# A change to a kernel

A Trainium2 kernel in Tile. Each change is traced through the code before it is run; then its result is given, and at the end why.

## The inputs

From the reference program:

~~~python
D_MODEL = 1024
BATCH = 1
SEQ = 512
DEPTH = 2
HEAD_DIM = 64
ROPE_THETA = 10000.0
NORM_EPS = 1e-6
D_FF = 4 * D_MODEL
Q_BLOCK = 128
A_HEADS = D_MODEL // (2 * HEAD_DIM)
IDX_HEADS = 4
DSA_TOPK = 256
B_HEADS = D_MODEL // (2 * HEAD_DIM)
B_KV_GROUPS = 2
CMP_BLOCK = 32
CMP_STRIDE = 16
CMP_HIDDEN = 256
SLC_BLOCK = 64
SLC_TOPN = 16
WINDOW = 512
C_HEADS = D_MODEL // (2 * HEAD_DIM)
EVEN_SPLITS = (A_HEADS * HEAD_DIM, HEAD_DIM, HEAD_DIM, IDX_HEADS * HEAD_DIM, HEAD_DIM, IDX_HEADS, B_HEADS * HEAD_DIM, 6 * B_KV_GROUPS * HEAD_DIM, 3 * B_HEADS)
EVEN_IN = sum(EVEN_SPLITS)
EVEN_MIX = (A_HEADS + B_HEADS) * HEAD_DIM
ODD_MIX = C_HEADS * 2 * HEAD_DIM
ODD_IN = 3 * ODD_MIX
DEPTH_2 = 1
GRID_W = 64
N_META = 16
EPS = 1e-6
NA_HEADS = 8
NA_HEAD_DIM = 64
NA_WIDTH = NA_HEADS * NA_HEAD_DIM
NA_WIN_H = 8
NA_WIN_W = 16
HG_HEADS = 4
HG_DK = 128
HG_DV = 128
HG_KDIM = HG_HEADS * HG_DK
HG_VDIM = HG_HEADS * HG_DV
HG_CHUNK = 16
D_FF_2 = 4 * D_MODEL
IN_COLS = sum(IN_SPLIT)
def setup_inputs(seed=0):
    out = dict(first_inputs(seed))
    for name, value in second_inputs(seed + 1).items():
        if name != "x":
            out[name + "_2"] = value
    return out
def setup_inputs(seed=0):
    import zlib
    import numpy as np
    out = dict(_drawn_inputs(seed))
    spreads = {}
    factors = {'even_cmp_pe': 7.324,
     'odd_lambda': 8.0,
     'hg_norm_2': 3.653,
     'na_rpb_2': 8.0,
     'hg_lb_logits_2': 5.391}
    for name, (base, spread) in spreads.items():
        noise = np.random.default_rng([zlib.crc32(name.encode()), seed]).standard_normal(out[name].shape)
        drawn = base * np.exp(spread * noise) if base else spread * noise
        out[name] = jnp.asarray(drawn.astype(out[name].dtype))
    for name, factor in factors.items():
        out[name] = (out[name] * factor).astype(out[name].dtype)
    return out
~~~

## The kernel

This version passes the check below. Parts that the changes do not touch are left out, as marked.

~~~python
import math
from collections import deque
from contextlib import ExitStack
import numpy as np
import concourse.bass as bass
import concourse.tile as tile
from concourse import mybir
from concourse._compat import with_exitstack
F32 = mybir.dt.float32
F32R = mybir.dt.float32r
I32 = mybir.dt.int32
AF = mybir.ActivationFunctionType
ALU = mybir.AluOpType
AX = mybir.AxisListType
P = 128
D = 1024
T = 512
KT = D // P
TT = T // P
# ... lines 20 to 24 left out
class View:
# ... lines 26 to 33 left out
    def rearrange(self, *a, **k):
        return View(self.ap.rearrange(*a, **k), self.own)
    def unsqueeze(self, *a):
        return View(self.ap.unsqueeze(*a), self.own)
    def to_broadcast(self, *a):
        return View(self.ap.to_broadcast(*a), self.own)
# ... lines 40 to 46 left out
class Slots:
# ... lines 48 to 50 left out
    def get(self):
        assert self.free, f"no free slot in {self.name}"
        i = self.free.popleft()
        return View(self.tiles[i], Own(self, i))
class Engine:
    def __init__(self, eng):
        self.eng = eng
# ... lines 58 to 68 left out
class Net:
    def __init__(self, ctx, tc, a, out, dbg=None):
# ... lines 71 to 75 left out
        self.const = pool("const")
        ps = pool("psum", space=bass.MemoryType.PSUM)
# ... lines 78 to 85 left out
        self.res = [self.const.tile([P, T], F32, name=f"res{k}") for k in range(KT)]
        self.sums = [self.const.tile([P, T], F32, name=f"sums{k}") for k in range(2)]
        self.weng = self.nc.vector
    def psum(self, **n):
        assert all(len(p.free) == len(p.tiles) for p in self.pools), [p.name for p in self.pools]
        assert sum(n.values()) <= 8
        self.pools, i = [], 0
        for name, c in n.items():
            self.pools.append(Slots(name, self.banks[i:i + c]))
            setattr(self, name, self.pools[-1])
            i += c
    def phase(self, n32, nr):
        self.end()
        self.heap, self.heapr = self.part(n32, nr)
    def inner(self, n32, nr):
        self.close(1)
        self.heap_in, self.heapr_in = self.part(n32, nr)
    def part(self, n32, nr):
        stack = ExitStack()
        pool = stack.enter_context(self.tc.tile_pool(name="part", bufs=1))
# ... lines 106 to 117 left out
    def slot(self, dt=F32, keep=False):
        if dt == F32R:
            heaps = self.heapr_in, self.heapr, self.core
        else:
            heaps = (self.heap,) if keep else (self.heap_in, self.heap)
        t = next((h for h in heaps if h.free), heaps[-1]).get()
        return t if dt in (F32, F32R) else t.bitcast(dt)
    def tiny(self, n=8, dt=F32):
        t = self.small.get()[:, :n]
        return t if dt == F32 else t.bitcast(dt)
    def merge(self, *streams, first=False):
        live = [[0, n, g] for g, n in streams]
        lead = live[0]
        while live and (lead in live or not first):
            s = min(live, key=lambda x: (x[0] + 1) / x[1])
            try:
                next(s[2])
# ... lines 135 to 140 stand in the diff
                pass
    def split(self, h, l, src, eng=None):
        self.nc.scalar.copy(h, src)
        (eng or self.nc.vector).tensor_tensor(l, src, h.bitcast(F32), op=ALU.subtract)
    def rsqrt(self, dst, v, n):
        nc = self.nc
        i = self.tiny(n, I32)
        b = self.tiny(n)
        nc.vector.tensor_scalar(i, v.bitcast(I32), 1, None, op0=ALU.logical_shift_right)
        nc.vector.tensor_scalar(dst.bitcast(I32), i, -1, 1597463007, op0=ALU.mult, op1=ALU.add)
        for _ in range(3):
            nc.vector.tensor_tensor(b, dst, dst, op=ALU.mult)
            nc.vector.scalar_tensor_tensor(b, b, -0.5, v, op0=ALU.mult, op1=ALU.mult)
            nc.vector.scalar_tensor_tensor(dst, b, 1.5, dst, op0=ALU.add, op1=ALU.mult)
    def mm3(self, ps, lh, ll, rh, rl, start, stop):
        te = self.nc.tensor
        te.matmul(ps, lh, rh, start=start, stop=False)
        te.matmul(ps, lh, rl, start=False, stop=False)
        te.matmul(ps, ll, rh, start=False, stop=stop)
    def wunit(self, src, split=True):
        raw = self.raw.get()
        self.nc.sync.dma_start(raw, src)
        if not split:
            return raw
        h = self.wsp.get()
# ... lines 166 to 172 stand in the diff
        for u in us:
            ps = [self.mm.get() for _ in range(2)]
            mw, mev = meta(u) if meta else (0, None)
            pm = self.mt.get() if mw else None
            for hf in hfs:
                wh, wl = self.wunit(units[u, hf])
                if before and u == us[0]:
                    before(hf)
                for s in range(2):
                    for k in range(4 * hf, 4 * hf + 4):
                        c = (k % 4) * 256 + s * P
                        self.mm3(ps[s], wh[:, c:c + P], wl[:, c:c + P], xh[k], xl[k], k == k0, k == k1)
# ... lines 185 to 190 stand in the diff
            for s in range(2):
                evac(2 * u + s, ps[s])
                ps[s] = None
            if mw:
# ... lines 195 to 201 stand in the diff
        for u in us:
            ps = [self.mm.get() for _ in range(2)]
            mw, mev = meta(u) if meta else (0, None)
            pm = self.mt.get() if mw else None
            for hf in hfs:
                wh, wl = self.wunit(units[u, hf])
                if before and u == us[0]:
                    before(hf)
                for k in range(4 * hf, 4 * hf + 4):
                    w = slice((k % 4) * 256, (k % 4) * 256 + 256)
                    for i in range(TT):
                        t = slice(i * P, (i + 1) * P)
                        o = ps[i // 2][:, (i % 2) * 256:(i % 2) * 256 + 256]
                        self.mm3(o, xh[k][:, t], xl[k][:, t], wh[:, w], wl[:, w],
                                 k == 0 and i % 2 == 0, k == last and i % 2 == 1)
                o = None
# ... lines 218 to 223 stand in the diff
            for i in range(TT):
                evac(u, i, ps[i // 2][:, (i % 2) * 256:(i % 2) * 256 + 256])
                if i % 2:
# ... lines 227 to 231 left out
    def meta_mm(self, ps, wh, wl, hf, hfs):
        n = ps.shape[1]
        for k in range(4 * hf, 4 * hf + 4):
            m, c = self.metas[:, k], (k % 4) * 256
            self.nc.tensor.matmul(ps, m, wh[:, c:c + n], start=k == 4 * hfs[0], stop=False)
            self.nc.tensor.matmul(ps, m, wl[:, c:c + n], start=False, stop=k == 4 * hfs[-1] + 3)
    def gain(self, gi):
        return self.gains[:, gi * KT:(gi + 1) * KT]
    def scaled(self, g, ks, xh, xl):
        nc = self.nc
        for k in ks:
            h, l = self.core.get(), self.core.get()
            nc.scalar.activation(h, self.res[k], AF.Copy, scale=g[:, k:k + 1])
            nc.vector.scalar_tensor_tensor(l, self.res[k], g[:, k:k + 1], h.bitcast(F32), op0=ALU.mult,
                                           op1=ALU.subtract)
            xh.append(h)
            xl.append(l)
# ... lines 249 to 257 left out
    def token_mean(self, of=0, eps=EPS):
        nc = self.nc
        ps = self.tr.get()
# ... lines 261 to 265 left out
    def token_rsqrt(self):
        v, r4 = self.token_mean(), self.tiny(TT)
        self.rsqrt(r4, v, TT)
        return r4
    def norm_scales(self):
        r4 = self.token_rsqrt()
# ... lines 272 to 274 left out
    def spread(self, r4):
        ps = self.tr.get()
        for i in range(TT):
            self.nc.tensor.matmul(ps[:, i * P:(i + 1) * P], r4[:, i:i + 1].to_broadcast([P, P]), self.ident,
                                  start=True, stop=True)
        return ps
    def replicate(self, r4, keep=False):
        nc = self.nc
        ps = self.spread(r4)
        R = self.slot(keep=keep)
        nc.scalar.copy(R, ps)
        return R
    def add_res(self, c, ps):
        self.nc.vector.tensor_tensor(self.res[c], ps, self.res[c], op=ALU.add)
    def last_res(self, c, ps):
        self.add_res(c, ps)
# ... lines 291 to 297 stand in the diff
        def stats():
            R[0] = self.replicate(self.token_rsqrt())
        for fc in range(4):
            uh, ul = [None] * 8, [None] * 8
            def evac(c, ps):
# ... lines 303 to 305 left out
                nc.vector.scalar_tensor_tensor(r, ps, 0.0, R[0], op0=ALU.max, op1=ALU.mult)
                nc.scalar.activation(q, r, AF.Square)
                uh[c] = self.slot(F32R)
                ul[c] = self.slot(F32R)
                self.split(uh[c], ul[c], q)
# ... lines 311 to 317 stand in the diff
        live = []
        while jobs or live:
            if jobs:
                live.append((jobs.popleft(), {}))
            gens = []
            for st, d in live:
                f, n, t0, t1 = st.pop(0)
                gens.append([t0, (t1 - t0) / n, f(d)])
            while gens:
                g = min(gens, key=lambda x: x[0])
                g[0] += g[1]
                try:
                    next(g[2])
                    yield
                except StopIteration:
                    gens.remove(g)
            live = [x for x in live if x[0]]
    def stages(self, first, middle, last, na=4):
        return [(first, na, 0.0, 0.6), (middle, 3, 0.3, 1.0), (last, 4, 0.1, 1.0)]
    def rope(self, y, n, i, dst, dup=False):
        nc = self.nc
        C = self.rope_c[:, i * 32:(i + 1) * 32]
        S = self.rope_s[:, i * 32:(i + 1) * 32]
# ... lines 341 to 344 left out
        yv = v(y)
        nc.vector.tensor_tensor(v(t1), yv, C.unsqueeze(1).unsqueeze(1).to_broadcast([P, n, 2, 32]), op=ALU.mult)
# ... lines 347 to 353 left out
    def transposes(self, srcs, pool):
        ps = pool.get()
        for i, s in enumerate(srcs):
            self.nc.tensor.transpose(ps[:, i * P:(i + 1) * P], s, self.ident)
        return ps
    def q_stacks(self, srcs, pool):
        nc = self.nc
        ps = self.transposes(srcs, pool)
# ... lines 362 to 368 left out
        ps = self.transposes(srcs, pool)
# ... lines 370 to 375 left out
        ps = self.sc.get()
# ... lines 377 to 380 left out
    def softmax_e(self, ps, i, e, bias=None):
# ... lines 382 to 430 left out
    def start(self):
        nc, a, c = self.nc, self.a, self.const
        self.psum(mm=4, sc=2, tr=2)
# ... lines 434 to 438 left out
        self.ident = c.tile([P, P], F32, name="ident")
        nc.gpsimd.memset(self.ident, 0.0)
        nc.gpsimd.affine_select(self.ident, self.ident, pattern=[[-1, P]], compare_op=ALU.not_equal, fill=1.0,
                                base=0, channel_multiplier=1)
# ... lines 443 to 446 left out
        self.causal = c.tile([P, T], F32, name="causal")
        nc.gpsimd.memset(self.causal, 0.0)
        last = self.causal[:, T - P:]
        nc.gpsimd.affine_select(last, last, pattern=[[-1, P]], compare_op=ALU.is_ge, fill=BIG,
                                base=0, channel_multiplier=1)
    def tables(self):
        self.pp = self.const.tile([P, 32], F32, name="pp")
        self.nc.sync.dma_start(self.pp, self.a["pp"])
        for n in ("rope_c", "rope_s", "rope_ns"):
            t = self.const.tile([P, TT * 32], F32, name=n)
            self.nc.sync.dma_start(t, self.a[n])
            setattr(self, n, t)
# ... lines 459 to 465 stand in the diff
            for k in range(4 * hf, 4 * hf + 4):
                nc.sync.dma_start(self.res[k], a["x"][:, k])
            self.scaled(self.gain(0), range(4 * hf, 4 * hf + 4), xh, xl)
        def after():
            self.weng = nc.gpsimd
            self.tables()
            for k in range(KT):
                self.tally(k)
            r4[:] = self.norm_scales()
        gates = self.slot()[:, :96].rearrange("p (i h) -> p i h", h=24)
        wi = self.tiny(16).rearrange("p (i h) -> p i h", h=4)
# ... lines 477 to 485 left out
        def evac(u, i, ps):
            if u == 0:
                if i % 2 == 0:
                    qi4[i // 2] = self.slot()
                dst = qi4[i // 2][:, (i % 2) * 256:(i % 2) * 256 + 256]
# ... lines 491 to 525 left out
        self.run(self.proj_b(W, xh, xl, evac, us=range(0, 2), before=before, after=after))
# ... lines 527 to 532 left out
        sel, qa, qb = [None], [], []
        cmp, ks, kw = {}, [], []
        def dense():
            yield from self.proj_b(W, xh, xl, evac, us=range(3, 5))
            yield from self.proj_b(W, xh, xl, heads_evac(qb, 7), us=range(7, 9))
            yield from self.proj_b(W, xh, xl, heads_evac(qa, 5), us=range(5, 7))
            xh.clear()
            xl.clear()
# ... lines 541 to 555 left out
        self.merge((self.proj_b(W, xh, xl, evac, us=(2,)), 3), (best, 8), first=True)
        side = side()
        self.merge((dense(), 18), (side, 18), (best, 44), first=True)
        self.run(side)
        self.psum(sc=4, tr=2, ob=2)
# ... lines 561 to 568 left out
        def dsa(h):
            def first(d):
# ... lines 571 to 585 left out
        ob, cq, pct = {}, {}, [None] * 2
        def group(g):
            def first(d):
# ... lines 589 to 598 left out
        def nsa(h, br):
            g = h // 4
            def first(d):
# ... lines 602 to 632 left out
        self.psum(mm=2, sc=3, tr=2, ob=1)
        self.merge((self.pipeline([dsa(h) for h in range(8)]), 90),
                   (self.proj_a(a["even_out"], oh, ol, self.add_res, hfs=(1,)), 8))
        qas.clear()
        qa.clear()
        sel = ka = va = None
# ... lines 639 to 671 left out
    def cmp_probs(self, d, g, cq, cmp, gates):
        nc = self.nc
        st = self.slot()
# ... lines 675 to 713 left out
    def compress(self, cmp, b, src, vmask, pe, w2):
# ... lines 715 to 728 left out
        src = None
# ... lines 730 to 747 left out
        tp = self.mm.get()
# ... lines 749 to 756 left out
        tp = t = x = u = None
        yield
        ps = self.mm.get()
        if b == 0:
# ... lines 761 to 765 left out
            kv = kc[:, :128].rearrange("p (g a c) -> p g a c", a=2, c=32)
# ... lines 767 to 769 left out
        else:
# ... lines 771 to 775 left out
            for g in range(2):
                t = self.slot()[:, :256]
                nc.vector.tensor_tensor(t.rearrange("p (h d) -> p h d", d=64),
                                        ps[:, g * 64:g * 64 + 64].unsqueeze(1).to_broadcast([P, 4, 64]),
                                        vmask.unsqueeze(2).to_broadcast([P, 4, 64]), op=ALU.mult)
                v = self.slot(F32R)
                self.split(v[:, :256], v[:, 256:], t)
                cmp["v"].append((v[:, :256], v[:, 256:]))
                t = v = None
        ps = kc = kv = pv = None
        yield
# ... lines 787 to 795 stand in the diff
            r4[:] = self.norm_scales()
            lam = self.slot()
            nc.sync.dma_start(lam[:, :256], a["lam"])
            lv = lam[:, :256].rearrange("p (a b d) -> p a b d", b=2, d=64)
            pr = lam[:, 256:384].rearrange("p (a d) -> p a d", d=64)
            nc.vector.tensor_tensor(pr, lv[:, :, 0], lv[:, :, 1], op=ALU.mult)
            lt = self.tiny(8)
            nc.vector.tensor_reduce(lt[:, :2], pr, op=ALU.add, axis=AX.X)
            nc.scalar.activation(lt[:, 2:4], lt[:, :2], AF.Exp)
            nc.vector.tensor_tensor(lt[:, 4:5], lt[:, 3:4], lt[:, 2:3], op=ALU.subtract)
            nc.vector.tensor_scalar(nlam, lt[:, 4:5], -LAMBDA_INIT, None, op0=ALU.add)
            nc.vector.tensor_scalar(sg, self.pp[:, 0:1], 1.0 - LAMBDA_INIT, None, op0=ALU.mult)
        oh, ol = [None] * 8, [None] * 8
        def proj(g, st, **kw):
            q, kd, v = st["q"], st["k"], st["v"]
            def evac(u, i, ps):
                y = self.slot()
                nc.scalar.activation(y[:, :256], ps, AF.Copy, scale=r4[u < 4][:, i:i + 1])
                if u < 4:
                    if i % 2 == 0:
                        q.append(self.slot())
                    self.rope(y[:, :256], 4, i, q[i // 2][:, (i % 2) * 256:(i % 2) * 256 + 256])
                elif u < 8:
                    kd.append(self.slot())
                    self.rope(y[:, :256], 4, i, kd[i], dup=True)
                else:
                    t = self.slot(F32R)
                    self.split(t[:, :256], t[:, 256:], y[:, :256], nc.gpsimd)
                    v.append(t)
            yield from self.proj_b(W, xh, xl, evac, us=(4 + g, g), **kw)
            done[0] = g + 1
            yield from self.proj_b(W, xh, xl, evac, us=(8 + g,))
        def job(g, h, st, of):
            def first(d):
# ... lines 830 to 852 left out
            def last(d):
# ... lines 854 to 861 left out
                if h == 1:
                    st.clear()
            def norm(d):
                rep = self.head_rsqrt(of, 1.0 / P)
                yield
                for s in range(2):
                    n = self.slot()
                    nc.vector.scalar_tensor_tensor(n, of[s], sg, rep(s), op0=ALU.mult, op1=ALU.mult)
                    of[s] = None
                    c = 2 * g + s
                    oh[c], ol[c] = self.slot(F32R), self.slot(F32R)
                    self.split(oh[c], ol[c], n)
                    yield
            return self.stages(first, self.p_transposes, last, 6) + ([(norm, 3, 0.2, 1.0)] if h else [])
# ... lines 876 to 882 stand in the diff
            xh.clear()
            xl.clear()
        den = dense()
        heads = self.pipeline([job(g, h, sts[g], ofs[g]) for g in range(4) for h in range(2)])
        self.merge((den, 27), (heads, 88), first=True)
        while oh[3] is None:
            next(heads)
        self.merge((heads, 28), (self.proj_a(a["odd_out"], oh, ol, self.add_res, hfs=(0,)), 8))
        self.run(self.proj_a(a["odd_out"], oh, ol, self.last_res, hfs=(1,)))
    def head_rsqrt(self, tiles, scale):
        nc = self.nc
        n = len(tiles)
        ps = self.tr.get()
        for h, f in enumerate(tiles):
            sq = self.slot()
            nc.scalar.activation(sq, f, AF.Square)
            for i in range(TT):
                c = h * TT + i
                nc.tensor.matmul(ps[:, c:c + 1], sq[:, i * P:(i + 1) * P], self.ones, start=True, stop=True)
        v = self.tiny(n * TT)
        nc.vector.tensor_scalar(v, ps[:, :n * TT], scale, EPS, op0=ALU.mult, op1=ALU.add)
        r = self.tiny(n * TT)
        self.rsqrt(r, v, n * TT)
        def rep(h):
            R = self.tr.get()
            for i in range(TT):
                c = h * TT + i
                nc.tensor.matmul(R[:, i * P:(i + 1) * P], r[:, c:c + 1].to_broadcast([P, P]), self.ident,
                                 start=True, stop=True)
            return R
        return rep
    def meta_tokens(self):
        nc, a = self.nc, self.a
        x = self.slot()
        nc.sync.dma_start(x[:, :128], a["meta"])
# ... lines 918 to 920 left out
        acc = self.tiny(16)
        nc.vector.tensor_reduce(acc, sq.rearrange("p (k t) -> p t k", t=16), op=ALU.add, axis=AX.X)
        ps = self.tr.get()
        nc.tensor.matmul(ps[:, :16], self.ones.to_broadcast([P, P]), acc, start=True, stop=True)
        v, r = self.tiny(16), self.tiny(16)
        nc.vector.tensor_scalar(v, ps[:, :16], 1.0 / D, EPS, op0=ALU.mult, op1=ALU.add)
        self.rsqrt(r, v, 16)
# ... lines 928 to 945 stand in the diff
        masks = [(ma, mb)[lv // 4][:, (lv % 4) * P:(lv % 4 + 1) * P] for lv in range(7)]
        ma = mb = None
        sel = self.tiny(16)[:64]
        nc.sync.dma_start(sel, a["sel16"])
        lb = self.tiny(16)
# ... lines 951 to 962 stand in the diff
            nc.vector.tensor_tensor(v, v, first, op=ALU.mult)
            nc.vector.tensor_scalar(v, v, EPS, None, op0=ALU.add)
            self.rsqrt(r, v, TT)
# ... lines 966 to 975 stand in the diff
            return ev
        V = [self.slot() for i in range(TT)]
# ... lines 978 to 984 stand in the diff
        nc.scalar.copy(vm[:16], ps[:16])
        ps = mi = None
        def gate(h, z, d, f_, k_):
            c = d * 4 + h
            nc.scalar.activation(f_, z, AF.Sigmoid)
            nc.scalar.activation(k_, z, AF.Sigmoid, scale=-1.0)
            nc.vector.tensor_scalar(f_, f_, lb[:, 8 + c:9 + c], lb[:, c:c + 1], op0=ALU.mult, op1=ALU.add)
            nc.gpsimd.tensor_scalar(k_, k_, lb[:, 8 + c:9 + c], 1.0, op0=ALU.mult, op1=ALU.mult)
        def head_proj(h, st):
            st["mz"] = self.slot()
            def evac(s, ps):
                s %= 4
                z = self.slot()
                nc.vector.tensor_tensor(z, ps, R[0], op=ALU.mult)
                if s < 2:
                    f, k = self.slot(), self.slot()
# ... lines 1001 to 1007 stand in the diff
            yield from self.proj_a(W, xh, xl, evac, us=(2 + 2 * h, 3 + 2 * h),
# ... lines 1009 to 1015 stand in the diff
                "p (r x) -> p r x", x=64)[:, :, 8:56].rearrange("p r (j c) -> p j r c", c=16)),
            (x[rows, 0:64].rearrange("p (r c) -> p r c", c=8), lambda y: y[rows].rearrange(
                "p (r x) -> p r x", x=64)[:, :, 0:8]),
# ... lines 1019 to 1022 left out
        def ev_k(j, ps):
            j -= 20
            for s in range(2):
                rows, other = slice(64 * s, 64 * s + 64), slice(64 - 64 * s, 128 - 64 * s)
                t = kz[2 * j + s] = self.slot(keep=True)
                nc.gpsimd.memset(t[other], 0.0)
                for dst, v in keyed(t, rows):
                    nc.vector.tensor_tensor(dst, v(ps), v(R[0]), op=ALU.mult)
        def ev_v(j, ps):
            t = self.slot()
            for dst, v in keyed(t, slice(0, P)):
                nc.vector.tensor_tensor(dst, v(ps), v(R[0]), op=ALU.mult)
            tp = self.transposes([t[:, c * P:(c + 1) * P] for c in range(4)], self.tr)
            h, l = self.slot(F32R), self.slot(F32R)
            self.split(h, l, tp)
            vt[j - 24] = (h, l)
        def ev_q(j, ps):
            t = q[j - 28] = self.slot()
            nc.vector.tensor_tensor(packed(t), tiled(ps), tiled(R8), op=ALU.mult)
        mk.append(self.slot(keep=True))
        mv.append(self.slot(keep=True))
# ... lines 1044 to 1055 stand in the diff
        R8 = None
        kmt = self.slot()[:, :P]
        nc.gpsimd.memset(kmt, 0.0)
        kp = self.sc.get()
        for j in range(4):
            nc.tensor.matmul(kp[:, j * 16:(j + 1) * 16], mk[0][:64, j * P:(j + 1) * P], sel, start=True, stop=True)
        for s in range(2):
            rows = slice(64 * s, 64 * s + 64)
# ... lines 1064 to 1066 left out
        pv = self.sc.get()
        nc.tensor.matmul(pv[:16], sel, mv[0][:64], start=True, stop=True)
        vmh, vml = self.slot(F32R), self.slot(F32R)
        self.split(vmh[:16], vml[:16], pv[:16])
# ... lines 1071 to 1089 stand in the diff
        def ev_gate(c, ps):
            t = self.slot()
            nc.vector.tensor_tensor(t, ps, R[0], op=ALU.mult)
            nc.scalar.activation(t, t, AF.Tanh, scale=0.5)
            gate_t[c % 8] = t
        def ev_hg(c, ps):
            mix[c] = t = gate_t.pop(c)
            nc.vector.scalar_tensor_tensor(t, t, 1.0, ps, op0=ALU.add, op1=ALU.mult)
        def ev_na(c, ps):
            t = gate_t.pop(c)
            nc.vector.scalar_tensor_tensor(t, t, 1.0, ps, op0=ALU.add, op1=ALU.mult)
            nc.gpsimd.tensor_tensor(t, mix[c], t, op=ALU.add)
# ... lines 1102 to 1105 left out
        def gated(u0, units, h, l, ev):
            for u in range(4):
                yield from self.proj_a(W, xh, xl, ev_gate, us=(u0 + u,))
                yield from self.proj_a(units, h, l, ev, us=(u,))
        self.merge((self.pipeline([self.na_head(h, q, kz, kmt, vt, vmh, vml, nah, nal, tiled, packed)
                                   for h in range(8)]), 96),
                   (gated(20, a["hg_out"], hgh, hgl, ev_hg), 20))
        hgh.clear()
        hgl.clear()
        self.run(gated(16, a["na_out"], nah, nal, ev_na))
        xh.clear()
# ... lines 1117 to 1230 stand in the diff
        W = 272
        def first(d):
            p = d["p"] = []
            bias = self.raw.get()
            nc.sync.dma_start(bias[:, :816], self.a["na_bias"][h])
            q, kz, km = qs[h // 2], kzs[h], kmt[:, h * 16:(h + 1) * 16]
            for i in range(TT):
                ps = self.sc.get()
# ... lines 1239 to 1281 left out
        def last(d):
# ... lines 1283 to 1285 left out
            hc = slice(h * 64, h * 64 + 64)
# ... lines 1287 to 1307 left out
    def final(self, y, out):
        nc = self.nc
        ps = self.spread(self.token_rsqrt())
        R = self.slot()
# ... lines 1312 to 1322 left out
def body(ctx, tc, a, out, dbg=None, upto=99):
# ... lines 1324 to 1332 left out
        return n.end()
    n.odd()
    n.dump("h2")
# ... lines 1336 to 1341 stand in the diff
    n.dump("h3")
    if upto <= 3:
        return n.end()
    n.second()
    y = [None] * KT
    def gained(c, ps):
        n.last_res(c, ps)
        y[c] = n.slot()
        n.nc.scalar.activation(y[c], n.res[c], AF.Copy, scale=n.gain(7)[:, c:c + 1])
    n.mlp(6, a["up2"], a["dn2"], gained)
    n.final(y, out)
    y.clear()
# ... lines 1354 to 1360 left out
def na_bias(rpb):
# ... lines 1362 to 1365 left out
    for t, (i, a, b) in enumerate(((0, 0, 1), (1, 1, 2), (3, 3, 0))):
# ... lines 1367 to 1370 left out
        st = np.clip(q[:, 1] - 8, 0, 48)[:, None]
# ... lines 1372 to 1375 left out
def prepare(i):
# ... lines 1377 to 1388 left out
    qa, ka, va, qi, ki, wi, qb, kv, gb = np.split(w, np.cumsum([512, 64, 64, 256, 64, 4, 512, 768])[:8], axis=1)
    kv = [kv[:, 128 * j:128 * j + 128] for j in range(6)]
# ... lines 1391 to 1413 left out
    heads = [x[:, h * P:(h + 1) * P] for h in range(4) for x in (zf, zb, qh, gh)]
# ... lines 1415 to 1440 left out
~~~

## The check

Each version is built for the chip and then run in the instruction-level simulator with its race detector on. The run must end, and the outputs must be finite and agree with the reference within bounds. A version can fail by a data race, a semaphore race, a deadlock, NaN or inf, wrong values, a read of memory that it has not written, or a refusal by the build. The simulator fills memory that was never written with NaN and refuses most reads of bytes that still belong to an earlier tile. Tile gives a tile its slot at its first write; tiles of one tag take their slots in the order in which the code first writes them, while other ready work may be reordered; a deadlock over slots is found when the kernel is built. The race detector takes semaphore waits and drains, with what follows from them, as order. Queue order serves between TensorE's matmuls and transposes, except in the row-tile case below; on another engine it does not order a compute instruction's write after an earlier compute instruction's read, whatever the distance. It also counts as data races, when nothing orders them, two engines on one PSUM bank and 32-partition quadrant, reads included; two matmuls from different row tiles of one tiling mode into one bank and quadrant; and two Pool instructions in which different Q7 cores both read or both write the same 16 partitions, the cores being counted from each operand's start partition. A wait on an engine's compute instruction covers its earlier compute instructions. Most reads of SBUF or PSUM bytes last written under another tensor's name are refused, padding included.

## Change 1, to the kernel above

~~~diff
--- before.py
+++ after.py
@@ -135,6 +135,9 @@
                 s[0] += 1
             except StopIteration:
                 live.remove(s)
+    def weave(self, a, na, b, nb):
+        for x in sorted([((i + 1) / na, 0) for i in range(na)] + [((i + 1) / nb, 1) for i in range(nb)]):
+            next((a, b)[x[1]], None)
     def run(self, *gens):
         for g in gens:
             for _ in g:
@@ -166,7 +169,7 @@
         l = self.wsp.get()
         self.split(h, l, raw, self.weng)
         return h, l
-    def proj_a(self, units, xh, xl, evac, us=None, hfs=None, before=None, after=None, meta=None):
+    def proj_a(self, units, xh, xl, evac, us=None, hfs=None, before=None, mid=None, after=None, meta=None):
         us = us or range(units.shape[0])
         hfs = hfs or range(units.shape[1])
         k0, k1 = 4 * hfs[0], 4 * hfs[-1] + 3
@@ -185,6 +188,8 @@
                 if mw:
                     self.meta_mm(pm[:64, :mw], wh, wl, hf, hfs)
                 wh = wl = None
+                if mid and u == us[0] and hf == hfs[0]:
+                    mid()
                 yield
             if after and u == us[0]:
                 after()
@@ -195,7 +200,7 @@
                 mev(pm[:64, :mw])
                 pm = None
             yield
-    def proj_b(self, units, xh, xl, evac, us=None, before=None, after=None, meta=None):
+    def proj_b(self, units, xh, xl, evac, us=None, before=None, mid=None, after=None, meta=None):
         us = us or range(units.shape[0])
         hfs = range(units.shape[1])
         last = 4 * len(hfs) - 1
@@ -218,6 +223,8 @@
                 if mw:
                     self.meta_mm(pm[:64, :mw], wh, wl, hf, hfs)
                 wh = wl = None
+                if mid and u == us[0] and hf == hfs[0]:
+                    mid()
                 yield
             if after and u == us[0]:
                 after()
@@ -291,7 +298,7 @@
         self.tally(c)
     def mlp(self, gi, wu, wd, last):
         nc = self.nc
-        self.phase(16, 40)
+        self.phase(16, 39)
         self.psum(mm=6, tr=2)
         self.weng = nc.vector
         xh, xl, R = [], [], [None]
@@ -311,7 +318,7 @@
             first = fc == 0
             self.run(self.proj_a(wu, xh, xl, evac, us=range(fc * 4, fc * 4 + 4),
                                  before=(lambda hf: self.scaled(self.gain(gi), range(4 * hf, 4 * hf + 4), xh, xl)) if first else None,
-                                 after=stats if first else None))
+                                 mid=stats if first else None))
             self.run(self.proj_a(wd[fc], uh, ul, last if fc == 3 else self.add_res))
     def pipeline(self, jobs):
         jobs = deque(jobs)
@@ -459,7 +466,7 @@
     def even(self):
         nc, a = self.nc, self.a
         W = a["even_in"]
-        self.phase(32, 24)
+        self.phase(32, 23)
         self.weng = nc.vector
         xh, xl, r4 = [], [], [None]
         def before(hf):
@@ -787,9 +794,9 @@
     def odd(self):
         nc, a = self.nc, self.a
         W = a["odd_in"]
-        self.phase(28, 28)
+        self.phase(28, 27)
         self.psum(mm=2, sc=3, tr=2, ob=1)
-        self.weng = nc.gpsimd
+        self.weng = nc.vector
         xh, xl, r4 = [], [], [None]
         nlam, sg = self.tiny(1), self.tiny(1)
         def after():
@@ -876,7 +883,7 @@
         done = [0]
         sts = [dict(q=[], k=[], v=[]) for g in range(4)]
         ofs = [[] for g in range(4)]
-        self.run(proj(0, sts[0], before=lambda hf: self.scaled(self.gain(1), range(4 * hf, 4 * hf + 4), xh, xl), after=after))
+        self.run(proj(0, sts[0], before=lambda hf: self.scaled(self.gain(1), range(4 * hf, 4 * hf + 4), xh, xl), mid=after))
         def dense():
             for g in range(1, 4):
                 yield from proj(g, sts[g])
@@ -928,18 +935,17 @@
         nc.vector.tensor_tensor(xv, xv, r.unsqueeze(1).to_broadcast([P, KT, 16]), op=ALU.mult)
         nc.vector.tensor_tensor(xv, xv, self.gains[:, 5 * KT:6 * KT].unsqueeze(2).to_broadcast([P, KT, 16]),
                                 op=ALU.mult)
-        self.metas = self.slot(F32R).rearrange("p (k t) -> p k t", t=64)
+        self.metas = self.const.tile([P, T], F32R, name="metas").rearrange("p (k t) -> p k t", t=64)
         nc.gpsimd.memset(self.metas.bitcast(F32), 0.0)
         nc.scalar.copy(self.metas[:, :, 0:16], xv)
         nc.vector.tensor_tensor(self.metas[:, :, 32:48], xv, self.metas[:, :, 0:16].bitcast(F32), op=ALU.subtract)
     def second(self):
         nc, a = self.nc, self.a
         W = a["in2"]
-        self.phase(24, 10)
-        self.inner(22, 0)
+        self.phase(12, 16)
+        self.inner(27, 0)
         self.psum(mm=3, mt=1, sc=2, tr=2)
-        self.weng = nc.gpsimd
-        self.meta_tokens()
+        self.weng = nc.vector
         ma, mb = self.slot(I32), self.slot(I32)
         nc.sync.dma_start(ma, a["masks"][:, :512])
         nc.sync.dma_start(mb[:, :384], a["masks"][:, 512:])
@@ -951,12 +957,12 @@
         nc.vector.tensor_tensor(lb[:, 0:8], self.pp[:, 5:13], self.pp[:, 13:21], op=ALU.subtract)
         nc.scalar.activation(lb[:, 8:16], lb[:, 0:8], AF.Sigmoid, scale=-1.0)
         nc.scalar.activation(lb[:, 0:8], lb[:, 0:8], AF.Sigmoid)
-        xh, xl, r4, R = [], [], [None], [None]
+        xh, xl, r4, R, F = [], [], [None], [None], [None]
         g45 = self.tiny(KT)
         nc.vector.tensor_tensor(g45, self.gain(4), self.gain(5), op=ALU.mult)
         def before(hf):
             self.scaled(g45, range(4 * hf, 4 * hf + 4), xh, xl)
-        def after():
+        def mid():
             first = self.token_rsqrt()
             v, r = self.token_mean(1, 0.0), self.tiny(TT)
             nc.vector.tensor_tensor(v, v, first, op=ALU.mult)
@@ -966,10 +972,12 @@
             nc.vector.tensor_tensor(r, r, first, op=ALU.mult)
             r4[0] = r
             R[0] = self.replicate(r, keep=True)
-            F = self.replicate(first)
+            F[0] = self.replicate(first)
+        def after():
             for k in range(KT):
-                nc.vector.scalar_tensor_tensor(self.res[k], self.res[k], self.gain(4)[:, k:k + 1], F, op0=ALU.mult,
+                nc.vector.scalar_tensor_tensor(self.res[k], self.res[k], self.gain(4)[:, k:k + 1], F[0], op0=ALU.mult,
                                                op1=ALU.mult)
+            F[0] = None
         def meta_sb(t, c):
             def ev(pm):
                 nc.scalar.copy(t[:64, c:c + pm.shape[1]], pm)
@@ -978,7 +986,7 @@
         mi, vm = self.slot(), self.slot()
         def ev_i(u, i, ps):
             nc.scalar.activation(V[i][:, u * 256:u * 256 + 256], ps, AF.Copy, scale=r4[0][:, i:i + 1])
-        self.run(self.proj_b(W, xh, xl, ev_i, us=(0, 1), before=before, after=after,
+        self.run(self.proj_b(W, xh, xl, ev_i, us=(0, 1), before=before, mid=mid, after=after,
                              meta=lambda u: (256, meta_sb(mi, u * 256))))
         ps = self.sc.get()
         nc.tensor.matmul(ps[:16], sel, mi[:64], start=True, stop=True)
@@ -1001,7 +1009,7 @@
                     gate(h, z, s, f, k)
                     st["f", s], st["k", s] = f, k
                 else:
-                    t = self.slot(keep=s == 3)
+                    t = self.slot()
                     nc.scalar.activation(t, z, AF.Sigmoid)
                     nc.gpsimd.tensor_tensor(t, z, t, op=ALU.mult)
                     st["qg"[s - 2]] = t
@@ -1009,7 +1017,7 @@
                                    meta=lambda u: (0, None) if u % 2 else (P, meta_sb(st["mz"], 0)))
         sts = [{} for h in range(4)]
         self.run(head_proj(0, sts[0]))
-        of = []
+        hgh, hgl = [], []
         kz, vt, q, mk, mv = [None] * 8, [None] * 4, [None] * 4, [], []
         keyed = lambda x, rows: (
             (x[rows, 128:512].rearrange("p (j r c) -> p j r c", r=8, c=16), lambda y: y[rows].rearrange(
@@ -1044,12 +1052,19 @@
         def na_keys():
             yield from self.proj_a(W, xh, xl, ev_k, us=(10, 11), meta=lambda u: (256, meta_sb(mk[0], (u - 10) * 256)))
             yield from self.proj_a(W, xh, xl, ev_v, us=(12, 13), meta=lambda u: (256, meta_sb(mv[0], (u - 12) * 256)))
-        for h in range(4):
-            nxt = (head_proj(h + 1, sts[h + 1]), 6) if h < 3 else (na_keys(), 12)
-            self.merge((self.hgrn(h, sts[h], V, vm, gate, sel, masks, of), 12), nxt)
+        def dense():
+            for h in range(1, 4):
+                yield from head_proj(h, sts[h])
+            yield from na_keys()
+        den = dense()
+        heads = self.pipeline([self.hgrn(h, sts[h], V, vm, gate, sel, masks, den, hgh, hgl) for h in range(4)])
+        self.weave(den, 6, heads, 8)
+        self.weave(den, 6, heads, 15)
+        self.weave(den, 6, heads, 17)
+        self.merge((den, 12), (heads, 28))
         V = vm = masks = ps = None
-        self.inner(1, 21)
-        self.psum(mm=2, sc=2, tr=2, ob=2)
+        self.inner(11, 16)
+        self.psum(mm=2, sc=3, tr=2, ob=1)
         R8 = self.slot()
         nc.vector.tensor_scalar(R8, R[0], SCALE, None, op0=ALU.mult)
         self.run(self.proj_a(W, xh, xl, ev_q, us=(14, 15)))
@@ -1071,19 +1086,6 @@
         pv = None
         mk.clear()
         mv.clear()
-        hgh, hgl = [], []
-        rep = self.head_rsqrt(of, 1.0 / P)
-        for h in range(4):
-            n = self.slot()
-            nc.vector.scalar_tensor_tensor(n, of[h], self.pp[:, 1 + h:2 + h], rep(h), op0=ALU.mult, op1=ALU.mult)
-            nc.gpsimd.tensor_tensor(n, n, sts[h]["g"], op=ALU.mult)
-            hh, hl = self.slot(F32R), self.slot(F32R)
-            self.split(hh, hl, n)
-            hgh.append(hh)
-            hgl.append(hl)
-            of[h] = n = hh = hl = None
-            sts[h].clear()
-        rep = None
         nah, nal = [None] * 4, [None] * 4
         gate_t, mix = {}, [None] * 8
         mxh, mxl = [None] * 8, [None] * 8
@@ -1117,114 +1119,136 @@
         xl.clear()
         nah.clear()
         nal.clear()
-        self.metas = None
         self.run(self.proj_a(a["w_o"], mxh, mxl, self.last_res))
-    def hgrn(self, h, st, V, vm, gate, sel, masks, out):
+    def hgrn(self, h, st, V, vm, gate, sel, masks, den, hgh, hgl):
         nc = self.nc
         hc = slice(h * P, (h + 1) * P)
-        q = st["q"]
-        zp = self.sc.get()
-        nc.tensor.matmul(zp[:, :16], st["mz"][:64, :P], sel, start=True, stop=True)
-        ms = self.slot()
-        mf, my, mt = ms[:, 0:16], ms[:, 16:32], ms[:, 32:48]
-        nc.scalar.copy(ms[:, 48:64], zp[:, :16])
-        zp = None
-        gate(h, ms[:, 48:64], 0, mf, my)
-        for c in (1, 2, 4, 8):
-            n = 16 // (2 * c)
-            tv = mf[:, :2 * n].rearrange("p (n a) -> p n a", a=2)
-            yv = my.rearrange("p (n a c) -> p n a c", a=2, c=c)
-            nc.vector.tensor_tensor(yv[:, :, 0], yv[:, :, 0], tv[:, :, 1:2].to_broadcast([P, n, c]), op=ALU.mult)
-            if c < 8:
-                nc.vector.tensor_tensor(mt[:, :n], tv[:, :, 0], tv[:, :, 1], op=ALU.mult)
-                mf, mt = mt, mf
-        tp = self.tr.get()
-        nc.tensor.transpose(tp[:16, :P], my, self.ident)
-        nc.scalar.copy(ms[:16, 64:192], tp[:16, :P])
-        tp = None
-        sp = self.sc.get()
-        nc.tensor.matmul(sp[:, :P], ms[:16, 64:192], vm[:16, hc], start=True, stop=True)
-        SF, SB, A = self.slot(), self.slot(), self.slot()
-        nc.scalar.copy(SF[:, :P], sp[:, :P])
-        sp = ms = mf = my = mt = tv = yv = None
-        yield
         def products(Y, Z):
             ps = self.sc.get()
             for n in range(TT):
                 t = slice(n * P, (n + 1) * P)
                 nc.tensor.matmul(ps[:, t], Y[:, t], Z[:, t], start=True, stop=True)
             return ps
-        Y = self.slot()
-        nc.gpsimd.tensor_tensor(Y, st["k", 0], st["k", 1], op=ALU.add)
-        nc.scalar.copy(A, products(Y, q))
-        Y = None
-        Zf, Zb = self.slot(), self.slot()
-        Tf, Tb, Yf, Yb = st["f", 0], st["f", 1], st["k", 0], st["k", 1]
-        nc.vector.tensor_tensor(Zf, q, Tf, op=ALU.mult)
-        nc.gpsimd.tensor_tensor(Zb, q, Tb, op=ALU.mult)
-        for x in (("f", 0), ("f", 1), ("k", 0), ("k", 1), "q", "mz"):
-            del st[x]
-        q = None
-        ta, tb_ = self.slot(), self.slot()
-        spare = (ta[:, :256], ta[:, 256:]), (tb_[:, :256], tb_[:, 256:])
-        yield
-        for lv, c in enumerate((1, 2, 4, 8, 16, 32, 64)):
-            n = T // (2 * c)
-            v = lambda x: x.rearrange("p (n a c) -> p n a c", a=2, c=c)
-            Y, Z = self.slot(), self.slot()
-            nc.scalar.copy(v(Y)[:, :, 0], v(Yf)[:, :, 0])
-            nc.scalar.copy(v(Y)[:, :, 1], v(Yb)[:, :, 1])
-            nc.scalar.copy(v(Z)[:, :, 0], v(Zb)[:, :, 0])
-            nc.scalar.copy(v(Z)[:, :, 1], v(Zf)[:, :, 1])
-            ps = products(Y, Z)
-            Y = Z = None
-            m = masks[lv].unsqueeze(1).to_broadcast([P, TT, P])
-            w = lambda x: x.rearrange("p (n t) -> p n t", t=P)
-            nc.vector.copy_predicated(w(A), m, w(ps))
-            ps = None
-            tf = Tf[:, :2 * n].rearrange("p (n a) -> p n a", a=2)
-            tb = Tb[:, :2 * n].rearrange("p (n a) -> p n a", a=2)
-            up = lambda eng, x, half, t, th: eng.tensor_tensor(
-                v(x)[:, :, half], v(x)[:, :, half], t[:, :, th:th + 1].to_broadcast([P, n, c]), op=ALU.mult)
-            up(nc.vector, Zf, 1, tf, 0)
-            up(nc.vector, Yf, 0, tf, 1)
-            up(nc.gpsimd, Zb, 0, tb, 1)
-            up(nc.gpsimd, Yb, 1, tb, 0)
-            nf, nb = spare[0][lv % 2][:, :n], spare[1][lv % 2][:, :n]
-            nc.vector.tensor_tensor(nf, tf[:, :, 0], tf[:, :, 1], op=ALU.mult)
-            nc.gpsimd.tensor_tensor(nb, tb[:, :, 0], tb[:, :, 1], op=ALU.mult)
-            Tf, Tb = nf, nb
+        def levels(d):
+            while "g" not in st:
+                next(den)
+            q = st.pop("q")
+            A, Y = self.slot(), self.slot()
+            Tf, Tb, Yf, Yb = (st.pop(x) for x in (("f", 0), ("f", 1), ("k", 0), ("k", 1)))
+            nc.gpsimd.tensor_tensor(Y, Yf, Yb, op=ALU.add)
+            nc.scalar.copy(A, products(Y, q))
+            Y = None
+            Zf, Zb = self.slot(), self.slot()
+            nc.vector.tensor_tensor(Zf, q, Tf, op=ALU.mult)
+            nc.gpsimd.tensor_tensor(Zb, q, Tb, op=ALU.mult)
+            q = None
+            ta, tb_ = self.slot(), self.slot()
+            spare = (ta[:, :256], ta[:, 256:]), (tb_[:, :256], tb_[:, 256:])
             yield
-        for X, S, Tt, order in ((Yf, SF, Tf, (0, 1, 2)), (Yb, SB, Tb, (3, 2, 1))):
-            tp = self.transposes([X[:, n * P:(n + 1) * P] for n in order], self.tr)
-            kt = self.slot()
-            nc.scalar.copy(kt[:, :384], tp[:, :384])
+            for lv, c in enumerate((1, 2, 4, 8, 16, 32, 64)):
+                n = T // (2 * c)
+                v = lambda x: x.rearrange("p (n a c) -> p n a c", a=2, c=c)
+                Y, Z = self.slot(), self.slot()
+                nc.scalar.copy(v(Y)[:, :, 0], v(Yf)[:, :, 0])
+                nc.scalar.copy(v(Y)[:, :, 1], v(Yb)[:, :, 1])
+                nc.scalar.copy(v(Z)[:, :, 0], v(Zb)[:, :, 0])
+                nc.scalar.copy(v(Z)[:, :, 1], v(Zf)[:, :, 1])
+                ps = products(Y, Z)
+                Y = Z = None
+                m = masks[lv].unsqueeze(1).to_broadcast([P, TT, P])
+                w = lambda x: x.rearrange("p (n t) -> p n t", t=P)
+                nc.vector.copy_predicated(w(A), m, w(ps))
+                ps = None
+                tf = Tf[:, :2 * n].rearrange("p (n a) -> p n a", a=2)
+                tb = Tb[:, :2 * n].rearrange("p (n a) -> p n a", a=2)
+                up = lambda eng, x, half, t, th: eng.tensor_tensor(
+                    v(x)[:, :, half], v(x)[:, :, half], t[:, :, th:th + 1].to_broadcast([P, n, c]), op=ALU.mult)
+                up(nc.vector, Zf, 1, tf, 0)
+                up(nc.vector, Yf, 0, tf, 1)
+                up(nc.vector, Zb, 0, tb, 1)
+                up(nc.gpsimd, Yb, 1, tb, 0)
+                nf, nb = spare[0][lv % 2][:, :n], spare[1][lv % 2][:, :n]
+                nc.vector.tensor_tensor(nf, tf[:, :, 0], tf[:, :, 1], op=ALU.mult)
+                nc.gpsimd.tensor_tensor(nb, tb[:, :, 0], tb[:, :, 1], op=ALU.mult)
+                Tf, Tb = nf, nb
+                yield
+            t = self.tiny(8)
+            nc.vector.tensor_copy(t[:, :4], Tf)
+            nc.gpsimd.tensor_copy(t[:, 4:], Tb)
+            d.update(A=A, Zf=Zf, Zb=Zb, Yf=Yf, Yb=Yb, Tf=t[:, :4], Tb=t[:, 4:])
+        def carry(d):
+            zp = self.sc.get()
+            nc.tensor.matmul(zp[:, :16], st.pop("mz")[:64, :P], sel, start=True, stop=True)
+            ms = self.slot()
+            mf, my, mt = ms[:, 0:16], ms[:, 16:32], ms[:, 32:48]
+            nc.scalar.copy(ms[:, 48:64], zp[:, :16])
+            zp = None
+            gate(h, ms[:, 48:64], 0, mf, my)
+            for c in (1, 2, 4, 8):
+                n = 16 // (2 * c)
+                tv = mf[:, :2 * n].rearrange("p (n a) -> p n a", a=2)
+                yv = my.rearrange("p (n a c) -> p n a c", a=2, c=c)
+                nc.vector.tensor_tensor(yv[:, :, 0], yv[:, :, 0], tv[:, :, 1:2].to_broadcast([P, n, c]), op=ALU.mult)
+                if c < 8:
+                    nc.vector.tensor_tensor(mt[:, :n], tv[:, :, 0], tv[:, :, 1], op=ALU.mult)
+                    mf, mt = mt, mf
+            yield
+            tp = self.tr.get()
+            nc.tensor.transpose(tp[:16, :P], my, self.ident)
+            nc.scalar.copy(ms[:16, 64:192], tp[:16, :P])
             tp = None
-            kv = self.sc.get()
-            for x, n in enumerate(order):
-                nc.tensor.matmul(kv[:, x * P:(x + 1) * P], kt[:, x * P:(x + 1) * P], V[n][:, hc], start=True, stop=True)
-            for x, n in enumerate(order):
-                nx = n + 1 if S is SF else n - 1
-                dst = S[:, nx * P:(nx + 1) * P]
-                src = kv[:, x * P:(x + 1) * P]
-                if S is SB and n == 3:
-                    nc.scalar.copy(dst, src)
-                else:
-                    nc.vector.scalar_tensor_tensor(dst, S[:, n * P:(n + 1) * P], Tt[:, n:n + 1], src,
-                                                   op0=ALU.mult, op1=ALU.add)
-            kv = kt = src = None
-        yield
-        o = self.tr.get()
-        for n in range(TT):
-            t = slice(n * P, (n + 1) * P)
-            nc.tensor.matmul(o[:, t], V[n][:, hc], A[:, t], start=True, stop=False)
-            if n < 3:
-                nc.tensor.matmul(o[:, t], SB[:, t], Zb[:, t], start=False, stop=False)
-            nc.tensor.matmul(o[:, t], SF[:, t], Zf[:, t], start=False, stop=True)
-        f = self.slot(keep=True)
-        nc.scalar.copy(f, o)
-        out.append(f)
-        yield
+            yield
+            sp = self.sc.get()
+            nc.tensor.matmul(sp[:, :P], ms[:16, 64:192], vm[:16, hc], start=True, stop=True)
+            SF, SB = self.slot(), self.slot()
+            nc.scalar.copy(SF[:, :P], sp[:, :P])
+            sp = ms = mf = my = mt = tv = yv = None
+            for X, S, Tt, order in (("Yf", SF, d["Tf"], (0, 1, 2)), ("Yb", SB, d["Tb"], (3, 2, 1))):
+                X = d.pop(X)
+                tp = self.transposes([X[:, n * P:(n + 1) * P] for n in order], self.tr)
+                X = None
+                kt = self.slot()
+                nc.scalar.copy(kt[:, :384], tp[:, :384])
+                tp = None
+                yield
+                kv = self.sc.get()
+                for x, n in enumerate(order):
+                    nc.tensor.matmul(kv[:, x * P:(x + 1) * P], kt[:, x * P:(x + 1) * P], V[n][:, hc],
+                                     start=True, stop=True)
+                for x, n in enumerate(order):
+                    nx = n + 1 if S is SF else n - 1
+                    dst = S[:, nx * P:(nx + 1) * P]
+                    src = kv[:, x * P:(x + 1) * P]
+                    if S is SB and n == 3:
+                        nc.scalar.copy(dst, src)
+                    else:
+                        nc.vector.scalar_tensor_tensor(dst, S[:, n * P:(n + 1) * P], Tt[:, n:n + 1], src,
+                                                       op0=ALU.mult, op1=ALU.add)
+                kv = kt = src = None
+                yield
+            o = self.tr.get()
+            for n in range(TT):
+                t = slice(n * P, (n + 1) * P)
+                nc.tensor.matmul(o[:, t], V[n][:, hc], d["A"][:, t], start=True, stop=False)
+                if n < 3:
+                    nc.tensor.matmul(o[:, t], SB[:, t], d["Zb"][:, t], start=False, stop=False)
+                nc.tensor.matmul(o[:, t], SF[:, t], d["Zf"][:, t], start=False, stop=True)
+            d.clear()
+            f = d["f"] = self.slot()
+            nc.scalar.copy(f, o)
+            yield
+        def norm(d):
+            f = d.pop("f")
+            rep = self.head_rsqrt([f], 1.0 / P)
+            yield
+            nc.vector.scalar_tensor_tensor(f, f, self.pp[:, 1 + h:2 + h], rep(0), op0=ALU.mult, op1=ALU.mult)
+            nc.gpsimd.tensor_tensor(f, f, st.pop("g"), op=ALU.mult)
+            hh, hl = self.slot(F32R), self.slot(F32R)
+            self.split(hh, hl, f)
+            hgh.append(hh)
+            hgl.append(hl)
+            yield
+        return [(levels, 8, 0.0, 1.0), (carry, 7, 0.0, 0.8), (norm, 2, 0.2, 0.6)]
     def na_head(self, h, qs, kzs, kmt, vts, vmh, vml, nah, nal, tiled, packed):
         nc = self.nc
         s = h % 2
@@ -1336,6 +1360,8 @@
     if upto <= 2:
         return n.end()
     def both(c, ps):
+        if c == 0:
+            n.meta_tokens()
         n.last_res(c, ps)
         n.tally(c, 1, n.gain(4))
     n.mlp(3, a["mlp_up"][1], a["mlp_dn"][1], both)
~~~

### Trace

1. Hunks in order.
 - `weave` added: interleaves two generators.
 - `mid` in `proj_a`/`proj_b`: a call after the first half of the first unit.
 - `mlp`: heapr 40→39; `stats` moves to `mid`. `even`: 24→23. `odd`: 28→27, `weng` to vector, `after` runs as `mid`.
 - `meta_tokens`: `metas` becomes a const tile, called from `both` at c == 0.
 - `second`: phase(24,10)/inner(22,0) becomes (12,16)/(27,0); `after` split in two; g loses `keep`; the head loop becomes a pipeline; then inner(11,16), psum sc=3 ob=1; the separate norm block goes.
 - `hgrn`: stages `levels`, `carry`, `norm`.

2. Space. A slot is P×T fp32, 2 KiB per partition. Old `second`: 24+10+22 = 56, then 24+10+1+21 = 56. New: 12+16+27 = 55 and 12+16+11+16 = 55, plus `metas` 2 KiB = 56. mlp 16+39+1, even 32+23+1, odd 28+27+1 are all 56. The total is unchanged to the byte. `tables` already adds const tiles while a part pool is open.

3. `mid` ordering. In `second`, is `res` rescaled before hf 1's `before` reads it? `mid` runs after hf 0 and only fills r4, R and F; the write of `self.res[k]` stayed in `after`, past both halves. In mlp, `stats` reads sums already tallied, and R[0] exists before any evac. In odd, r4 is set before `evac` reads `r4[u < 4]`. The `mid` work uses `tr` banks while `mm` banks, and in `second` the `mt` bank too, hold the open groups, so no `first_mm` clears a live sum; the Trainium skill says the clear covers only the written bank and quadrants.

4. `metas`. Writers: gpsimd memset of the whole [P,8,64], then scalar and vector over 0:16 and 32:48, all under the const name, in mlp(3). `meta_mm` reads it only in `second`. c == 0 occurs once with `last` (fc == 3). `gains` and `ones` exist by then. The mlp heap of 16 holds R and a few temporaries, and `tr` has two free banks.

5. Yield counts. `head_proj`: 2 units × (2 halves + 1) = 6; `na_keys`: 4 × 3 = 12. `levels` 1+7 = 8, `carry` 2+4+1 = 7, `norm` 2. Rounds: 8, 15, 17, 17, 9, 2; the last three make 28. These match the weave arguments. At each tie at 1.0 the sort puts den first, so head h+1's "g" is written before `levels(h+1)`; `while "g" not in st` never has to drain den.

6. Stage handover. `d.update` happens after the last yield of `levels`, that is in the next `next(heads)`, before the pipeline builds round 2. So `carry` finds Tf, Tb, Yf, Yb. At lv 6, n = 512/128 = 4, so `t[:, :4]` and `t[:, 4:]` take exactly the four chunk products, from two engines on disjoint columns.

7. PSUM slots, mm=3 mt=1 sc=2 tr=2. `products`, zp, sp and kv are all released before a yield. `o` stays held across carry's last yield, one `tr`; `norm` takes one `tr` at a time (`ps` dropped on return from `head_rsqrt`, then R of `rep(0)`). Two suffice. The groups in `o` finish one after another, so start=True of the next column block clears nothing still accumulating.

8. SBUF slots, heap_in 27, heap 12. Persistent in heap_in: masks 2, V 4, vm 1 = 7. In heap: R, mk, mv = 3. Each projected head holds 7; `levels` holds 11 early, 9 late, plus 2 for Y, Z.
 Round 1: at most 7+11+7 = 25.
 Round 2: 7+7+7 = 21 at the start, 25 after the first levels call, 26 with head 2's mz; lv 0 spills Z for a moment. At carry's third call SB goes to heap; at den's third call head 2's second k spills. SB is freed at the round's end.
 Round 3: 27 used after head 3's mz; SF and SB of head 1 and later head 3's second k spill. At the end, heap holds head 2's k and head 3's k besides R, mk, mv.

9. Does `ev_k` find room with `keep=True`, heap only? It needs eight. Den's third call (3/12) comes after heads call 6: 3 + 2 spills + 4 = 9 of 12. Den's sixth (6/12) comes after heads call 13. Round 4's order is carry, levels, carry, levels, norm, carry, levels, carry, levels, norm, carry, levels, carry; its eleventh call is carry's fifth, whose `X = d.pop(X)` then `X = None` frees head 2's spilled k. Then 3 + 1 + 8 = 12. That fits exactly, and heap_in has room for all temporaries (about 22 used).

10. F32R slots: vt 8, hgh/hgl 8, heapr 16; exact. None sits in heapr_in (0), so `inner(11, 16)` closes nothing they need.

11. Closing of heap_in: every key of each `st` is popped (q, f, k, mz, g), `d.clear()` drops the rest, `norm` pops f. V, vm and masks are set to None and finished generators drop their frames. PSUM is free again before `psum(mm=2, sc=3, ...)`.

12. After it: f32 capacity 23 instead of 25, but the four `of` and four g that used to sit in heap are gone; kz 8, R, mk, mv, q 4, R8 make 16 early on. Peak use inside `na_head` lies in lines left out, as do the odd and even F32R peaks and the size of `small`. ob=1: one job at a time is in each stage, though the lines taking from ob are left out.

13. Operands. `norm`: f in SBUF, rep(0) in PSUM, a [P,1] scalar from pp; only one PSUM tensor input. gpsimd touches SBUF only, all starts at partition 0, so the Q7 cores line up with their own partitions. `up(nc.vector, Zb, ...)` has two SBUF inputs in quadrant 0. `f` is rewritten in place by vector, then gpsimd, with Tile ordering it. Scaling by g after the norm is the old arithmetic per head; pp column 1+h matches, and hgh is appended in head order since norms run one round apart.

14. Weighing. No ordering, initialisation or numeric fault appears. The riskiest access is the second set of `keep=True` slots in `ev_k`, which fills heap to 12 of 12; `X = d.pop(X)` in carry's fifth call, one round-4 step ahead, closes it. What remains is slot room in unprinted code, which would show as a refusal at build. The forecast is that the version passes.

Verdict before the run: it passes the check (chance of passing: 82 in 100).

### Result

The version passed the check.

## Why change 1 passed

A near version was refused by the build:

~~~text
ValueError: Not enough space for pool "part" with 112 kb per partition, max_allocated=0 in MemoryType.SB. There was 110.6875 kb per partition left
  Pool allocated at kernel.py:105
  line 1460, in kernel: with ExitStack() as ctx:
~~~

From that version to this one (the hunks that bear on the fault; 6 others are left out):

~~~diff
--- before.py
+++ after.py
@@ -299,5 +299,5 @@
     def mlp(self, gi, wu, wd, last):
         nc = self.nc
-        self.phase(16, 40)
+        self.phase(16, 39)
         self.psum(mm=6, tr=2)
         self.weng = nc.vector
@@ -467,5 +467,5 @@
         nc, a = self.nc, self.a
         W = a["even_in"]
-        self.phase(32, 24)
+        self.phase(32, 23)
         self.weng = nc.vector
         xh, xl, r4 = [], [], [None]
@@ -795,7 +795,7 @@
         nc, a = self.nc, self.a
         W = a["odd_in"]
-        self.phase(28, 28)
+        self.phase(28, 27)
         self.psum(mm=2, sc=3, tr=2, ob=1)
-        self.weng = nc.gpsimd
+        self.weng = nc.vector
         xh, xl, r4 = [], [], [None]
         nlam, sg = self.tiny(1), self.tiny(1)
~~~

The change could most easily have broken on SBUF space. It moves `metas` out of a heap slot into `self.const.tile([P, T], F32R, name="metas")`, 512 four-byte elements or 2 KiB per partition, held beside every phase's pool.

The near version already had that tile but still opened 56-slot pools: `self.phase(16, 40)`, `self.phase(32, 24)` and `self.phase(28, 28)`. At 2 KiB a slot each is 112 KiB. The message says "112 kb" were asked of "110.6875 kb per partition left", so 1.3125 KiB were missing. It names the pool at `part`, not the phase; likely it was `even`, the first to open one.

The passing version writes `self.phase(16, 39)`, `self.phase(32, 23)` and `self.phase(28, 27)`: 55 slots, 110 KiB, which fits with 0.6875 KiB over. `second` also comes to 55, as 12+16+27 and then 12+16+11+16.

Before the change 56 slots fitted because `metas` was one of `second`'s own slots, not a constant. The deciding rule, that const tiles and the open pools share one partition budget, comes from the message and the code's sizes. The refused build gave no program to run.

On a chip. No chip run of this version is shown, and a pass in the simulator leaves that open.

The trace in hindsight. The forecast was right. No step that it rests on is false. Step 14's "one round-4 step ahead" is loose: by step 9's own count carry's fifth call is the eleventh, and heads calls 12 and 13 also come before den's sixth.

Step 2 decided it: 55 slots plus 2 KiB for `metas` equals the old 56, in every phase. It compared totals; the 0.6875 KiB margin comes only from the message.

Recounted and agreeing: 8, 7 and 2 stage yields; rounds of 8, 15, 17, 17, 9, 2, the last three summing to 28; carry's fifth call as round 4's eleventh; 3 + 1 + 8 = 12 heap slots.

Step 12 rested on left-out lines (`na_head`, `ob`, the odd and even F32R peaks, `small`), and step 9's "about 22 used" is a rough count. The pass settles those slot doubts for the build. Step 14 ranked the `ev_k` slots as riskiest, while the near version broke on pool space instead.

To carry over. When a tile moves from a per-phase pool to a constant pool, add its bytes to every phase that stays open beside it, including phases that never use it, and check that each has that much room left over or gives back what is missing.
